# A change to a kernel

A Trainium2 kernel in raw Bass. Each change is traced through the code before it is run; then its result is given, and at the end why.

## The inputs

From the reference program:

~~~python
D_MODEL = 1024
BATCH = 1
SEQ = 512
DEPTH = 1
CHUNK = 64
EPS = 1e-6
ATTN_HEADS = 16
ATTN_KV_HEADS = 4
HEAD_DIM = 64
WINDOW = 128
WINDOW_CHUNKS = WINDOW // CHUNK
ROPE_THETA = 10000.0
Q_W = ATTN_HEADS * HEAD_DIM
KV_W = ATTN_KV_HEADS * HEAD_DIM
SSD_INNER = 2 * D_MODEL
SSD_HEAD_DIM = 64
SSD_HEADS = SSD_INNER // SSD_HEAD_DIM
SSD_GROUPS = 4
SSD_HPG = SSD_HEADS // SSD_GROUPS
SSD_STATE = 128
SSD_CONV = 4
BC_W = SSD_GROUPS * SSD_STATE
SSD_CONV_DIM = SSD_INNER + 2 * BC_W
D_FF = 2816
FFN_CONV = 3
IN_WIDTHS = (Q_W, KV_W, KV_W, SSD_INNER, SSD_CONV_DIM, SSD_HEADS, D_MODEL, D_MODEL)
D_IN = sum(IN_WIDTHS)
kernel_name = "hybrid_swa_sink_ssd_convffn_block"
_drawn_inputs = setup_inputs
def setup_inputs(seed: int = 0) -> dict:
    key = jax.random.key(seed)
    ks = jax.random.split(key, 24)
    nrm = lambda k, shape, scale: jax.random.normal(k, shape, jnp.float32) * scale
    gain = lambda k, n: 1.0 + nrm(k, (DEPTH, n), 0.05)
    dt0 = jnp.exp(jax.random.uniform(ks[6], (DEPTH, SSD_HEADS), jnp.float32,
                                     math.log(1e-3), math.log(1e-1)))
    offsets = jax.random.randint(ks[1], (BATCH, 1), 0, 4096, dtype=jnp.int32)
    return {
        "x": nrm(ks[0], (BATCH, SEQ, D_MODEL), 1.0),
        "positions": offsets + jnp.arange(SEQ, dtype=jnp.int32)[None, :],
        "mix_pre_norm": gain(ks[2], D_MODEL),
        "w_in": nrm(ks[3], (DEPTH, D_MODEL, D_IN), D_MODEL ** -0.5),
        "attn_sinks": nrm(ks[4], (DEPTH, ATTN_HEADS), 0.5),
        "ssd_conv_w": nrm(ks[5], (DEPTH, SSD_CONV, SSD_CONV_DIM), SSD_CONV ** -0.5),
        "ssd_conv_b": nrm(ks[7], (DEPTH, SSD_CONV_DIM), 0.02),
        "ssd_dt_bias": dt0 + jnp.log(-jnp.expm1(-dt0)),
        "ssd_a_log": jnp.log(jax.random.uniform(ks[8], (DEPTH, SSD_HEADS), jnp.float32, 1.0, 16.0)),
        "ssd_d": 1.0 + nrm(ks[9], (DEPTH, SSD_HEADS), 0.05),
        "ssd_norm": gain(ks[10], SSD_INNER),
        "w_attn_out": nrm(ks[11], (DEPTH, Q_W, D_MODEL), Q_W ** -0.5),
        "w_ssd_out": nrm(ks[12], (DEPTH, SSD_INNER, D_MODEL), SSD_INNER ** -0.5),
        "w_out": nrm(ks[13], (DEPTH, D_MODEL, D_MODEL), D_MODEL ** -0.5),
        "mix_post_norm": gain(ks[14], D_MODEL),
        "ffn_pre_norm": gain(ks[15], D_MODEL),
        "w_up": nrm(ks[16], (DEPTH, D_MODEL, 2 * D_FF), D_MODEL ** -0.5),
        "ffn_conv_w": nrm(ks[17], (DEPTH, FFN_CONV, 2 * D_FF), FFN_CONV ** -0.5),
        "ffn_conv_b": nrm(ks[18], (DEPTH, 2 * D_FF), 0.02),
        "w_down": nrm(ks[19], (DEPTH, D_FF, D_MODEL), D_FF ** -0.5),
        "ffn_post_norm": gain(ks[20], D_MODEL),
    }
def setup_inputs(seed=0):
    import zlib
    import numpy as np
    out = dict(_drawn_inputs(seed))
    spreads = {}
    factors = {'attn_sinks': 8.0, 'ffn_conv_b': 3.464}
    for name, (base, spread) in spreads.items():
        noise = np.random.default_rng([zlib.crc32(name.encode()), seed]).standard_normal(out[name].shape)
        drawn = base * np.exp(spread * noise) if base else spread * noise
        out[name] = __import__('jax').numpy.asarray(drawn.astype(out[name].dtype))
    for name, factor in factors.items():
        out[name] = (out[name] * factor).astype(out[name].dtype)
    return out
~~~

## The kernel

This version passes the check below. Parts that the changes do not touch are left out, as marked.

~~~python
from contextlib import ExitStack
import concourse.bass as bass
from concourse import mybir
F32 = mybir.dt.float32
F32R = mybir.dt.float32r
I32 = mybir.dt.int32
ALU = mybir.AluOpType
ACT = mybir.ActivationFunctionType
AX_X = mybir.AxisListType.X
P = 128
EPS = 1e-6
ROPE_THETA = 10000.0
# ... lines 13 to 16 left out
def hybrid_block(nc, x, positions, mix_pre_norm, w_in, attn_sinks, ssd_conv_w, ssd_conv_b, ssd_dt_bias,
                 ssd_a_log, ssd_d, ssd_norm, w_attn_out, w_ssd_out, w_out, mix_post_norm,
                 ffn_pre_norm, w_up, ffn_conv_w, ffn_conv_b, w_down, ffn_post_norm, out):
    S, D = x.shape[1], x.shape[2]
    NT, KD = S // P, D // P
# ... lines 22 to 24 left out
    QW, KW = QH * HD, HD
# ... lines 26 to 39 left out
    FF = w_down.shape[1]
    KF = FF // P
# ... lines 42 to 49 left out
    N_D = N_C2 + 3 * NG
    N_E = N_D + KD // 2
    N_F = N_E + KF
    w_in, w_at, w_so = w_in[0], w_attn_out[0], w_ssd_out[0]
    w_o, w_u, w_d = w_out[0], w_up[0], w_down[0]
    x2, out2 = x[0], out[0]
    ctx = ExitStack()
    with ctx:
        def sb(name, shape, dt=F32, where=ctx):
            return where.enter_context(nc.sbuf_tensor(name, shape, dt))
        def sem(name):
            return ctx.enter_context(nc.semaphore(name))
# ... lines 62 to 66 left out
        oT = sb("oT", [P, KD, S])
        yT = sb("yT", [P, KI, S])
        ident = sb("ident", [P, P])
        par = sb("par", [P, 2, P])
        small = sb("small", [P, 64])
# ... lines 72 to 76 left out
        prow = sb("prow", [P, 3, P], where=gctx)
# ... lines 78 to 92 left out
        rtmp = sb("rtmp", [P, QW + KW], where=gctx)
        va = sb("va", [P, NT + 1, HD], where=gctx)
        qT = sb("qT", [P, 2, S], where=gctx)
        kT = sb("kT", [P, S], where=gctx)
        conv = sb("conv", [P, 6, S], where=gctx)
        tanh_c = sb("tanh_c", [P, 2, S], where=gctx)
        b_tok = sb("b_tok", [P, S], where=gctx)
# ... lines 100 to 121 left out
        def two(v):
            return v.rearrange("p a b -> p (a b)")
        rhi = sb("rhi", [P, KF, S], F32R)
        rlo = sb("rlo", [P, KF, S], F32R)
        gt = sb("gt", [P, 2, S])
# ... lines 127 to 132 stand in the diff
        ps = ctx.enter_context(nc.psum_tensor("ps", [P, 8, 512], F32))
        S_ = {}
        for name in (
            "x_in0", "x_in1", "x_in2", "x_in3", "consts_in", "par_in", "par2_in", "posT_ok", "pool_c", "loaded0", "loaded1", "hi_done", "lo_done", "blk_done",
            "act_chain", "dve_chain", "pool_chain", "xsq", "rstd", "xn", "xT_mm", "u_plain", "uhi_ok", "u_ok", "u2_ok", "yv_zero", "parT_mm", "par_ok",
# ... lines 138 to 144 left out
            "mg_hi", "mg_lo", "mg_lo2", "res_in", "out_mm", "d_sq", "d_rstd", "d_h", "h_sq", "h_rstd", "hn_ok", "hT_mm", "h_plain", "h_hi", "h_ok",
            "up_mm", "ftap", "fconv", "ftanh", "f_ok", "fhi_ok", "flo_ok", "fpar_ok", "dn_mm", "e_sq", "e_rstd", "e_ok", "stored",
# ... lines 147 to 152 left out
        def bank(b, n=512):
            return ps[:, b, 0:n]
        def plain(t):
            return two(work[:, 2 * t:2 * t + 2, :]).rearrange("p (k c) -> p k c", k=KD)
        def tile_done(eng, G, f):
            if f % 2 == 0:
                eng.wait_ge(s["conv_mm"], G * 3 + (f // 2 + 1))
            else:
                eng.wait_ge(s["blk_done"], G * PER_G + (3 + f // 2))
# ... lines 162 to 165 left out
        def _(sp):
            def put(n, pieces):
                if n >= 2:
                    sp.wait_ge(s["lo_done"], n - 1)
                for dst, src in pieces:
                    sp.dma_start(dst, src).then_inc(loaded[n % 2], 64 // len(pieces))
            def rows_of(w, k0, nk, c0, width):
                return w[k0 * P:(k0 + nk) * P, c0:c0 + width].rearrange("(k p) n -> p k n", p=P)
            for t in range(2):
                sp.dma_start(xin[:, t, :], x2[t * P:(t + 1) * P, :]).then_inc(x_in[t], 16)
            for k in range(TAPS):
                sp.dma_start(prow[k * XT:(k + 1) * XT, 0, :], ssd_conv_w[0, k].rearrange("(t c) -> t c", c=P)).then_inc(s["par_in"], 16)
            at = TAPS * XT
            for v in (ssd_conv_b[0], mix_pre_norm[0]):
                n = v.shape[0] // P
                sp.dma_start(prow[at:at + n, 0, :], v.rearrange("(t c) -> t c", c=P)).then_inc(s["par_in"], 16)
                at += n
            sp.dma_start(posi[:, :], positions[0].rearrange("(t c) -> t c", c=P)).then_inc(s["par_in"], 16)
            for t in range(2, NT):
                sp.dma_start(xin[:, t, :], x2[t * P:(t + 1) * P, :]).then_inc(x_in[t], 16)
            def late_parameters():
                rows = ffn_conv_w[0].rearrange("k (t c) -> (k t) c", c=P)
                sp.dma_start(prow[:, 2, :], rows[0:P]).then_inc(s["par2_in"], 16)
                at = 0
                for v in (ssd_norm[0], ffn_pre_norm[0], ffn_conv_b[0]):
                    n = v.shape[0] // P
                    sp.dma_start(prow[at:at + n, 1, :], v.rearrange("(t c) -> t c", c=P)).then_inc(s["par2_in"], 16)
                    at += n
                sp.dma_start(prow[at:at + FTAPS * 2 * KF - P, 1, :], rows[P:]).then_inc(s["par2_in"], 16)
            for g in range(NG):
# ... lines 196 to 204 left out
                if g == 0:
                    for j, v in enumerate((ssd_dt_bias, ssd_a_log, ssd_d)):
                        sp.dma_start(hp[:, j, :], v[0].partition_broadcast(P)).then_inc(s["consts_in"], 16)
                    sp.dma_start(sinks[:, :], attn_sinks[0].partition_broadcast(P)).then_inc(s["consts_in"], 16)
# ... lines 209 to 227 left out
            for b in range(KD // 2):
                put(N_D + b, [(raw[b % 2].rearrange("p (k n) -> p k n", k=2), rows_of(w_o, 2 * b, 2, 0, D))])
                if b == 0:
                    sp.wait_ge(s["split_lo"], KD + KI)
                    sp.dma_start(resid, x2.rearrange("(t p) d -> p t d", p=P)).then_inc(s["res_in"], 16)
                if b == KD // 2 - 1:
                    sp.wait_ge(s["mg_lo"], KD - 2)
                    sp.dma_start(normw[:, 0, :], mix_post_norm[0].partition_broadcast(P)).then_inc(s["res_in"], 16)
                    sp.dma_start(normw[:, 1, :], ffn_post_norm[0].partition_broadcast(P)).then_inc(s["res_in"], 16)
            for j in range(KF):
# ... lines 238 to 247 stand in the diff
            def link(ins):
                chain[0] += 1
                ins.then_inc(s["pool_chain"], 1)
                pool.wait_ge(s["pool_chain"], chain[0])
            for t_, v in ((ident, 0.0), (tri, 1.0), (above_f, 1.0)):
                link(pool.memset(t_[:, :], v))
            link(pool.memset(small[:, 0:1], -0.5))
# ... lines 255 to 258 left out
            pool.affine_select(out=ident[:, :], in_=ident[:, :], compare_op=ALU.not_equal, fill=1.0, base=0,
# ... lines 260 to 264 left out
            def inverse_root(dst, ssum, scale, done):
                pool.tensor_scalar(dst, ssum, scale, EPS, ALU.mult, ALU.add).then_inc(s["pool_c"], 1)
                count[0] += 1
                pool.wait_ge(s["pool_c"], count[0])
                pool.tensor_tensor(dst, dst, small[:, 0:1], ALU.pow).then_inc(s[done], 1)
            count = [HALF + 3]
            def root_x(t):
                pool.wait_ge(s["xsq"], t + 1)
                inverse_root(small[:, 8 + t:9 + t], small[:, 4 + t:5 + t], 1.0 / D, "rstd")
# ... lines 274 to 279 left out
            link(pool.tensor_tensor(r3(w0[:, 0:NA]), small[:, 12:16].unsqueeze(2).to_broadcast([P, NT, HALF]),
                                    inv[:, :].unsqueeze(1).to_broadcast([P, NT, HALF]), ALU.mult))
            link(pool.tensor_scalar(w1[:, 0:NA], w0[:, 0:NA], 1.0 / 6.283185307179586, MAGIC, ALU.mult, ALU.add))
            link(pool.tensor_scalar(w1[:, 0:NA], w1[:, 0:NA], -MAGIC, None, ALU.add))
# ... lines 284 to 293 left out
            pool.tensor_scalar(w0[:, NA:2 * NA], w1[:, NA:2 * NA], -1.0, 1.5707963267948966, ALU.mult, ALU.add).then_inc(s["ang_ok"], 1)
# ... lines 295 to 300 left out
            def group(i, p):
# ... lines 302 to 313 left out
                for t in range(NT):
# ... lines 315 to 330 left out
                    pool.tensor_scalar(small[:, 20:21], small[:, 16:17], 1.0 / (4 * XW), EPS, ALU.mult,
                                       ALU.add).then_inc(s["pool_c"], 1)
                    pool.wait_ge(s["pool_c"], T + (base + 1))
                    pool.wait_ge(s["yn_ok"], T)
                    pool.tensor_tensor(small[:, 17:18], small[:, 20:21], small[:, 0:1], ALU.pow).then_inc(s["yrstd"], 1)
            with pool.Fori(0, NG // 2) as i:
                group(i, 0)
                group(i, 1)
            count[0] = base + NG * NT
# ... lines 340 to 355 stand in the diff
                act.wait_ge(loaded[sl], landed)
                if n_next is not None:
                    act.wait_ge(s["blk_done"], n_next)
                act.activation(whi[sl][:, 0:width] if into is None else into, raw[sl][:, 0:width], ACT.Copy).then_inc(s["hi_done"], 1)
            def square_x(t):
                act.wait_ge(x_in[t], 16)
                act.activation(junk[:, t * D:(t + 1) * D], xin[:, t, :], ACT.Square,
                               accum_out=small[:, 4 + t:5 + t]).then_inc(s["xsq"], 1)
# ... lines 364 to 369 left out
            act.wait_ge(s["parT_mm"], 2)
            NCP = (TAPS + 1) * XT
            act.activation(par[:, 0, NCP:P], ps[:, 7, NCP:P], ACT.Copy).then_inc(s["par_ok"], 1)
            act.activation(par[:, 0, 0:NCP], ps[:, 7, 0:NCP], ACT.Copy, scale=0.5).then_inc(s["par_ok"], 1)
            act.activation(small[:, 12:16], ps[:, 7, P:P + NT], ACT.Copy).then_inc(s["posT_ok"], 1)
# ... lines 375 to 379 left out
            act.wait_ge(s["parT_mm"], 4)
            act.activation(par[:, 1, 0:KI], ps[:, 3, 0:KI], ACT.Copy, scale=0.5).then_inc(s["par_ok"], 1)
            act.activation(par[:, 1, KI:NR1], ps[:, 3, KI:NR1], ACT.Copy).then_inc(s["par_ok"], 1)
            act.activation(fcw[:, :, :].rearrange("p k t -> p (k t)")[:, 0:P], ps[:, 3, NR1:NR1 + P], ACT.Copy).then_inc(s["par_ok"], 1)
# ... lines 384 to 391 left out
            def group(i, p):
# ... lines 393 to 403 left out
                def turn_y(t, first_tile, b):
                    act.activation(yT[:, bass.ds(first_tile, 4), t * P:(t + 1) * P],
                                   bank(b).rearrange("p (f c) -> p f c", f=4), ACT.Copy).then_inc(s["yT_sb"], 1)
                def tok(f):
                    act.wait_ge(s["tok_mm"], G * 5 + (f + 1))
                    if f == 0:
                        act.activation(b_tok[:, :], bank(0), ACT.Copy).then_inc(s["tok_sb"], 1)
# ... lines 411 to 421 left out
                for t in range(NT):
                    if t < NT - 1:
                        act.wait_ge(s["qkv_mm"], G * (NT - 1) + (t + 1))
                    else:
                        act.wait_ge(s["blk_done"], G * PER_G + 2)
# ... lines 427 to 429 left out
                    act.activation(va[0:64, t, :], ps[0:64, t, vc], ACT.Copy).then_inc(s["va_ok"], 1)
                    act.activation(va[64:128, t + 1, :], ps[64:128, t, vc], ACT.Copy).then_inc(s["va_ok"], 1)
                    act.activation(qkv_sb[:, t, :], bank(t, QKV), ACT.Copy).then_inc(s["qkv_sb"], 1)
# ... lines 433 to 457 left out
                act.activation(dec[:, :, :, :].rearrange("p a t h -> p (a t h)"), bank(3, 3 * NT * SH), ACT.Exp).then_inc(s["decay_ok"], 1)
# ... lines 459 to 464 left out
                for t in range(NT):
# ... lines 466 to 487 left out
                    else:
                        act.wait_ge(s["blk_done"], G * PER_G + PER_G)
                    act.wait_ge(s["zg_ok"], T)
                    act.wait_ge(s["wsq"], T)
                    act.activation(tanh_z[:, :], bank(t % 2), ACT.Tanh, scale=0.5).then_inc(s["ztanh"], 1)
# ... lines 493 to 496 left out
                    act.activation(pT[:, :, :].rearrange("p h l -> p (h l)"), bank(4), ACT.Copy).then_inc(s["pT_sb"], 1)
                    act.wait_ge(s["o_mm"], T + 1)
                    act.activation(oT[:, bass.ds(G * 2, 2), t * P:(t + 1) * P],
                                   bank(4, 2 * P).rearrange("p (f c) -> p f c", f=2), ACT.Copy, scale=0.5).then_inc(s["o_sb"], 1)
                    act.wait_ge(s["w_ok"], T + 1)
                    act.activation(tanh_z[:, :], yv[:, :], ACT.Square, accum_out=small[:, 16:17]).then_inc(s["wsq"], 1)
# ... lines 503 to 507 left out
            for k in range(KD):
                act.activation(rhi[:, KD + k, :], oT[:, k, :], ACT.Copy).then_inc(s["split_hi"], 1)
            act.wait_ge(s["yT_mm"], NG * NT + 1)
            act.activation(yT[:, KI - 4:KI, (NT - 1) * P:S], bank(7).rearrange("p (f c) -> p f c", f=4), ACT.Copy).then_inc(s["yT_sb"], 1)
# ... lines 512 to 514 left out
            def gate_a(i, first=False):
# ... lines 516 to 518 left out
                for m in range(2):
                    if m == 0:
                        act.wait_ge(s["ga_mm"], i + 1)
                    else:
                        act.wait_ge(s["blk_done"], n + 1)
                    act.wait_ge(s["at_ok"], i * 2)
                    act.activation(tga[m], bank(m), ACT.Tanh, scale=0.5).then_inc(s["ga_tanh"], 1)
# ... lines 526 to 530 left out
            act.wait_ge(s["blk_done"], N_C2)
            for k in range(KD, KI):
                act.activation(rhi[:, k, :], yT[:, k, :], ACT.Copy, scale=par[:, 1, SN + k:SN + k + 1]).then_inc(s["split_hi"], 1)
            with act.Fori(0, NG // 2) as i:
                for q in range(6):
# ... lines 536 to 538 left out
                    if j == 0:
                        for m in range(2):
                            if m == 0:
                                act.wait_ge(s["gb_mm"], i * 2 + (r + 1))
                            else:
                                act.wait_ge(s["blk_done"], n + 1)
                            act.wait_ge(s["so_ok"], i * 4 + 2 * r)
                            act.activation(tga[m], bank(4 + m), ACT.Tanh, scale=0.5).then_inc(s["gb_tanh"], 1)
            act.wait_ge(s["blk_done"], N_D - 2)
            for k in range(KD):
                act.wait_ge(s["so_ok"], k + 1)
                act.activation(uhi[:, k, :], oT[:, k, :], ACT.Copy).then_inc(s["mg_hi"], 1)
# ... lines 551 to 553 left out
                act.wait_ge(s["h_plain"], t + 1)
                act.activation(uhi[:, :, t * P:(t + 1) * P], plain(t), ACT.Copy).then_inc(s["h_hi"], 1)
            def out_square(t):
                if t < NT - 1:
# ... lines 558 to 568 stand in the diff
                act.activation(two(work[:, 2 * t:2 * t + 2, :]), resid[:, t, :], ACT.Copy,
                               scale=small[:, 36 + t:37 + t]).then_inc(s["hn_ok"], 1)
            for b in range(1, KD // 2):
                hi_of(N_D + b)
            hi(0, 64 * (N_E // 2 + 1), N_D, into=ahead_hi[0])
# ... lines 574 to 589 stand in the diff
                hi(q, 64 * (N_E // 2 + 2), N_E - 1 + q)
            def up(i, first=False):
                for q in range(2):
                    n = i * 2 + (N_E + q)
# ... lines 594 to 596 left out
                    for v in range(2):
                        if v == 0:
                            act.wait_ge(s["up_mm"], J + 1)
                        else:
                            act.wait_ge(s["blk_done"], n + 1)
                        act.activation(work[:, v, :], bank(2 * q + v), ACT.Identity, scale=fpar[:, q, FTAPS - 1, v:v + 1],
                                       bias=fpar[:, q, FTAPS, v:v + 1]).then_inc(s["ftap"], 1)
                    if not first:
                        hi(q, 64 * (i + ((N_E + q + 2) // 2 + 1)), n + 1)
                    act.wait_ge(s["fconv"], J + 1)
                    act.activation(work[:, 2, :], work[:, 0, :], ACT.Tanh).then_inc(s["ftanh"], 1)
                    act.wait_ge(s["f_ok"], J + 1)
                    act.activation(rhi[:, bass.ds(J, 1), :], work[:, 3:4, :], ACT.Copy).then_inc(s["fhi_ok"], 1)
            up(0, True)
            with act.Fori(1, KF // 2) as i:
# ... lines 612 to 624 stand in the diff
            def link(ins):
                links["n"] += 1
                ins.then_inc(s["dve_chain"], 1)
                dve.wait_ge(s["dve_chain"], links["base"] + links["n"])
            def lo(sl, done, width=BLK, h=None, into=None):
                dve.wait_ge(s["hi_done"], done)
# ... lines 631 to 638 left out
            dve.wait_ge(s["par_in"], 16 * 7)
            link(dve.tensor_copy(rtmp[0:NT, 0:P], posi[:, :]))
            def weigh(t, turned, weight, done):
                dve.wait_ge(s[turned], t + 1)
                dve.tensor_tensor(plain(t), two(ps[:, 2 * t:2 * t + 2, :]).rearrange("p (k c) -> p k c", k=KD),
                                  weight.unsqueeze(2).to_broadcast([P, KD, P]), ALU.mult).then_inc(s[done], 1)
            def rest(t, hi_name, done, n=KD):
                dve.wait_ge(s[hi_name], t + 1)
                c = slice(t * P, (t + 1) * P)
                dve.tensor_tensor(ulo[:, 0:n, c], plain(t)[:, 0:n, :], uhi[:, 0:n, c].bitcast(F32), ALU.subtract).then_inc(s[done], 1)
            for t in range(NT + 2):
                if t < NT:
                    dve.wait_ge(s["rstd"], t + 1)
                    dve.tensor_scalar(xin[:, t, :], xin[:, t, :], small[:, 8 + t:9 + t], None, ALU.mult).then_inc(s["xn"], 1)
# ... lines 653 to 671 left out
            def group(i, p):
# ... lines 673 to 686 left out
                def silu(f):
                    dve.wait_ge(s["tanhed"], G * 6 + (f + 1))
                    dve.scalar_tensor_tensor(out=conv[:, f, :], in0=tanh_c[:, f % 2, :], scalar=1.0, in1=conv[:, f, :],
                                             op0=ALU.add, op1=ALU.mult).then_inc(s["silu_ok"], 1)
# ... lines 691 to 723 left out
                link(dve.tensor_scalar(dtw[:, 3, :], dtw[:, 2, :], 2.0, None, ALU.add))
# ... lines 725 to 728 left out
                for d in range(15, 1, -2):
                    link(dve.scalar_tensor_tensor(out=dtw[:, 3, :], in0=dtw[:, 3, :], scalar=1.0 / d, in1=dtw[:, 5, :],
                                                  op0=ALU.add, op1=ALU.mult))
                link(dve.scalar_tensor_tensor(out=dtw[:, 3, :], in0=dtw[:, 3, :], scalar=1.0, in1=dtw[:, 4, :],
                                              op0=ALU.add, op1=ALU.mult))
                link(dve.tensor_scalar(dtw[:, 0, :], dtw[:, 0, :], 0.0, None, ALU.max))
                dts = dt_s[:, :, :].rearrange("p t h -> p (t h)")
                link(dve.scalar_tensor_tensor(out=dts, in0=dtw[:, 3, :], scalar=2.0, in1=dtw[:, 0, :], op0=ALU.mult, op1=ALU.add))
# ... lines 737 to 754 left out
                def norm_y(T):
                    dve.wait_ge(s["yrstd"], T + 1)
                    dve.tensor_scalar(yv[:, :], yv[:, :], small[:, 17:18], 0.5, ALU.mult, ALU.mult).then_inc(s["yn_ok"], 1)
                for t in range(NT):
# ... lines 759 to 766 stand in the diff
                            m = decay_m[:, 4 * q:4 * q + 4, :]
                            dve.tensor_tensor(m, m, cb_m[:, :].unsqueeze(1).to_broadcast([P, 4, P]), ALU.mult).then_inc(s["m_ok"], 1)
                    def times_dt():
                        dve.wait_ge(s["y_mm"], T)
                        if t == 0:
# ... lines 772 to 778 stand in the diff
                    mx = sm[:, 1, :].rearrange("p (a b) -> p a b", a=2)
                    if t == 0:
                        link(dve.memset(sc[0:64, :, :, 64:P], MASKED))
                    link(dve.tensor_reduce(sm[:, 0, :].rearrange("p (a b) -> p a b", a=2), sc, AX_X, ALU.max))
                    link(dve.tensor_tensor(sm[:, 1, :], sm[:, 0, :], sinkg[:, :], ALU.max))
                    dve.wait_ge(s["pT_mm"], T)
                    link(dve.tensor_tensor(pr[:, :, :, 0:P], sc, mx.unsqueeze(3).to_broadcast([P, 2, 2, P]), ALU.subtract))
                    dve.tensor_tensor(probs[:, :, P:P + 1], sinkg[:, :].unsqueeze(2), sm[:, 1, :].unsqueeze(2),
                                      ALU.subtract).then_inc(s["smx"], 1)
# ... lines 788 to 799 stand in the diff
                    dve.scalar_tensor_tensor(out=zg[:, :], in0=tanh_z[:, :], scalar=1.0, in1=bank(t % 2),
                                             op0=ALU.add, op1=ALU.mult).then_inc(s["zg_ok"], 1)
                    dve.wait_ge(s["y_mm"], T + 1)
                    dve.wait_ge(s["xd_ok"], T + 1)
                    if t:
                        link(dve.tensor_tensor(h8(yv[:, :]), h8(bank(6)), heads(dec[:, 1, t, :], SH, HD), ALU.mult))
                        dve.tensor_tensor(yv[:, :], yv[:, :], bank(5), ALU.add).then_inc(s["y_done"], 1)
                        dve.wait_ge(s["y_done"], T + 1)
                        link(dve.tensor_tensor(yv[:, :], yv[:, :], xd[:, :], ALU.add))
                    else:
                        dve.wait_ge(s["yT_mm"], G * NT + 1)
                        dve.tensor_tensor(yv[:, :], bank(6), xd[:, :], ALU.add).then_inc(s["y_done"], 1)
# ... lines 812 to 814 left out
                    if t < NT - 1:
                        dve.wait_ge(s["st_mm"], G * (NT - 1) + (t + 1))
                        if t == 0:
                            dve.tensor_copy(state[:, :], bank(7)).then_inc(s["st_ok"], 1)
                        else:
                            link(dve.tensor_tensor(h8(state[:, :]), h8(state[:, :]), heads(dec[:, 2, t, :], SH, HD), ALU.mult))
                            dve.tensor_tensor(state[:, :], state[:, :], bank(7), ALU.add).then_inc(s["st_ok"], 1)
# ... lines 822 to 829 left out
            for k in range(KD):
                dve.wait_ge(s["split_hi"], k + 1)
                dve.tensor_tensor(rlo[:, KD + k, :], oT[:, k, :], rhi[:, KD + k, :].bitcast(F32), ALU.subtract).then_inc(s["split_lo"], 1)
# ... lines 833 to 838 left out
            def gate_a(i, first=False):
# ... lines 840 to 843 left out
                for m in range(2):
# ... lines 845 to 847 left out
                    else:
                        dve.wait_ge(s["blk_done"], n + 2)
                    dve.scalar_tensor_tensor(out=oT[:, bass.ds(i * 2 + m, 1), :], in0=gt[:, m:m + 1, :], scalar=1.0,
                                             in1=ps[:, 2 + m:3 + m, :], op0=ALU.add, op1=ALU.mult).then_inc(s["at_ok"], 1)
# ... lines 852 to 857 left out
            with dve.Fori(0, NG // 2) as i:
                links["n"], links["base"] = 0, i * 4 + before
                for q in range(6):
# ... lines 861 to 863 left out
                    if j == 2:
                        for m in range(2):
# ... lines 866 to 868 left out
                            else:
                                dve.wait_ge(s["blk_done"], n + 1)
                            link(dve.scalar_tensor_tensor(out=tga[m], in0=tga[m], scalar=1.0, in1=bank(6 + m),
                                                          op0=ALU.add, op1=ALU.mult))
                            o_ = oT[:, bass.ds(i * 4 + (2 * r + m), 1), :]
                            dve.tensor_tensor(o_, o_, gt[:, m:m + 1, :], ALU.add).then_inc(s["so_ok"], 1)
            links["n"], links["base"] = before + 4 * (NG // 2), 0
            for k in range(KD - 2, KD):
                dve.wait_ge(s["mg_hi"], k + 1)
                dve.tensor_tensor(ulo[:, k, :], oT[:, k, :], uhi[:, k, :].bitcast(F32), ALU.subtract).then_inc(s["mg_lo2"], 1)
            for b in range(1, KD // 2):
# ... lines 880 to 903 stand in the diff
            weigh_h(3)
            rest_h(3)
            for q in range(2):
                lo(q, N_E + 3 + q)
            before = links["n"]
            UP_LINKS = 2 * 4
            def up(i, first=False):
                links["n"], links["base"] = 0, i * UP_LINKS + before
                for q in range(2):
                    J = i * 2 + q
                    n = J + N_E
                    for v in range(2):
                        dve.tensor_copy(fpar[:, q, :, v:v + 1], fcw[:, :, bass.ds(J + KF * v, 1)]).then_inc(s["fpar_ok"], 1)
                    for v in range(2):
                        dve.wait_ge(s["ftap"], J * 2 + (v + 1))
                        for k in range(FTAPS - 2, -1, -1):
                            sh = FTAPS - 1 - k
                            ins = dve.scalar_tensor_tensor(out=work[:, v, sh:], in0=ps[:, 2 * q + v, 0:S - sh],
                                                           scalar=fpar[:, q, k, v:v + 1], in1=work[:, v, sh:], op0=ALU.mult, op1=ALU.add)
# ... lines 923 to 927 left out
                    link(dve.scalar_tensor_tensor(out=work[:, 2, :], in0=work[:, 2, :], scalar=1.0, in1=work[:, 0, :],
                                                  op0=ALU.add, op1=ALU.mult))
                    dve.wait_ge(s["flo_ok"], J)
                    dve.tensor_tensor(work[:, 3, :], work[:, 2, :], work[:, 1, :], ALU.mult).then_inc(s["f_ok"], 1)
                    dve.wait_ge(s["fhi_ok"], J + 1)
                    dve.tensor_tensor(rlo[:, bass.ds(J, 1), :], work[:, 3:4, :], rhi[:, bass.ds(J, 1), :].bitcast(F32),
# ... lines 934 to 937 left out
            up(0, True)
            with dve.Fori(1, KF // 2) as i:
                up(i)
# ... lines 941 to 952 stand in the diff
                return w.rearrange("p (k n) -> p k n", k=k)
            def features(b, sl, m, acts, first=True, last=True, span=slice(0, S), split=None):
                hi_, lo_ = (tiles(w, KD) for w in split or (whi[sl][:, :], wlo[sl][:, :]))
                for k in range(KD):
                    ah, al = acts(k)
                    c = slice(m * P, (m + 1) * P)
                    pe.matmul(bank(b)[:, span], hi_[:, k, c], ah[:, span], start=first and k == 0, stop=False)
                    pe.matmul(bank(b)[:, span], hi_[:, k, c], al[:, span], start=False, stop=False)
                    ins = pe.matmul(bank(b)[:, span], lo_[:, k, c], ah[:, span], start=False, stop=last and k == KD - 1)
# ... lines 962 to 967 left out
                return uhi[:, k, :], ulo[:, k, :]
            def turn_tile(t, src, done):
                for k in range(KD):
# ... lines 971 to 987 stand in the diff
            pe.transpose(ps[:, 3, NR1:NR1 + P], prow[:, 2, :], ident[:, :]).then_inc(s["parT_mm"], 1)
            def turn_y(b):
                for f in range(4):
                    ins = pe.transpose(ps[:, b, f * P:(f + 1) * P], yv[:, f * P:(f + 1) * P], ident[:, :])
                ins.then_inc(s["yT_mm"], 1)
            def group(i, p):
# ... lines 994 to 999 left out
                for h in range(2):
                    sl = block_ready(h)
                    wh, wl = (w[sl][:, 0:4 * QKV].rearrange("p (k n) -> p k n", k=4) for w in (whi, wlo))
                    for t in range(NT):
# ... lines 1004 to 1009 left out
                        for k in range(4):
                            ins = tokens(bank(t, QKV), uhi[:, 4 * h + k, c], ulo[:, 4 * h + k, c], wh[:, k, :], wl[:, k, :],
                                         h == 0 and k == 0, h == 1 and k == 3)
                        if t == NT - 1:
                            ins.then_inc(s["blk_done"], 1)
                        elif h == 1:
# ... lines 1016 to 1020 left out
                def conv_tiles(j):
                    sl = block_ready(j)
                    for m in range(2):
# ... lines 1024 to 1032 left out
                        features(4 + f % 4, sl, m, u).then_inc(s["conv_mm"] if m == 0 else s["blk_done"], 1)
# ... lines 1034 to 1061 left out
                for t in range(NT):
# ... lines 1063 to 1070 left out
                    for q in range(2):
# ... lines 1072 to 1074 left out
                        pe.matmul(bank(2 + q), above[:, :], seg_lo[:, q, :], start=False, stop=True).then_inc(s["seg_mm"], 1)
# ... lines 1076 to 1080 left out
                    pe.matmul(bank(6, P), conv[:, 0, c], conv[:, 1, c], start=True, stop=True).then_inc(s["cb_mm"], 1)
# ... lines 1082 to 1100 left out
                    def z_tile(halves=range(2)):
# ... lines 1102 to 1108 left out
                        for h in halves:
# ... lines 1110 to 1114 left out
                            if t == NT - 1:
                                ins.then_inc(s["blk_done"], 1)
# ... lines 1117 to 1143 left out
                    if t < NT - 1:
# ... lines 1145 to 1149 left out
                        pe.matmul(bank(7), b_tok[:, c], xdtd[:, :], start=True, stop=True).then_inc(s["st_mm"], 1)
# ... lines 1151 to 1166 left out
            def gate_a(i, first=False):
# ... lines 1168 to 1171 left out
                features(1, 0, 1, u).then_inc(s["blk_done"], 1)
# ... lines 1173 to 1183 left out
                features(3, 1, 1, o).then_inc(s["blk_done"], 1)
# ... lines 1185 to 1190 left out
            with pe.Fori(0, NG // 2) as i:
                for q in range(6):
                    r, j = divmod(q, 3)
                    pe.wait_ge(s["lo_done"], i * 6 + (N_C2 + q + 1))
                    if j == 0:
                        pe.wait_ge(s["gb_tanh"], i * 4 + 2 * r)
                        features(4, q % 2, 0, u).then_inc(s["gb_mm"], 1)
                        features(5, q % 2, 1, u).then_inc(s["blk_done"], 1)
                    elif j == 1:
# ... lines 1200 to 1202 left out
                        features(7, q % 2, 1, y, True, False).then_inc(s["blk_done"], 1)
                    else:
                        pe.wait_ge(s["split_lo"], KD + KI)
                        y = lambda k: (rhi[:, KD + k, :], rlo[:, KD + k, :])
# ... lines 1207 to 1216 stand in the diff
                                     wh[:, k, 512 * h:512 * h + 512], wl[:, k, 512 * h:512 * h + 512],
                                     b == 0 and k == 0, b == n - 1 and k == 1)
                    return ins
                def ready(b):
                    pe.wait_ge(s["lo_done"], n0 + b + 1)
# ... lines 1222 to 1241 stand in the diff
            order = range(NT)
            def turn_h(t):
                pe.wait_ge(s["hn_ok"], t + 1)
                turn_tile(t, two(work[:, 2 * t:2 * t + 2, :]), "hT_mm")
# ... lines 1246 to 1252 stand in the diff
            all_tokens(KD // 2, N_D, uhi, ulo, merged_ok, bank_ok, "out_mm", between)
            half = slice(0, S // 2), slice(S // 2, S)
            for q in range(2):
                pe.wait_ge(s["lo_done"], N_E + q + 1)
# ... lines 1257 to 1264 stand in the diff
                features(2 * q + 1, q, 1, u, span=half[1], split=(ahead_hi[q], ahead_lo[q])).then_inc(s["blk_done"], 1)
            def up(i):
                for q in range(2):
                    J = i * 2 + q
                    pe.wait_ge(s["lo_done"], J + (N_E + 1))
                    pe.wait_ge(s["f_ok"], J - 1)
                    features(2 * q, q, 0, u).then_inc(s["up_mm"], 1)
                    features(2 * q + 1, q, 1, u).then_inc(s["blk_done"], 1)
            with pe.Fori(1, KF // 2) as i:
                up(i)
            order = (3, 2, 0, 1)
            def bank_ok(b):
                if b < 4:
                    pe.wait_ge(s["f_ok"], KF - 1 + b // 2)
            all_tokens(KF // 2, N_F, rhi, rlo, lambda k: pe.wait_ge(s["flo_ok"], k), bank_ok, "dn_mm")
# ... lines 1280 to 1302 left out
~~~

## The check

Each version is built for the chip and then run in the instruction-level simulator with its race detector on. The run must end, and the outputs must be finite and agree with the reference within bounds. A version can fail by a data race, a semaphore race, a deadlock, NaN or inf, wrong values, a read of memory that it has not written, or a refusal by the build. The simulator fills memory that was never written with NaN and refuses most reads of bytes that still belong to an earlier tile.

## Change 1, to the kernel above

~~~diff
--- before.py
+++ after.py
@@ -127,6 +127,7 @@
         tga = [gt[:, m, :] for m in range(2)]
         resid = xin
         work = yT[:, 8:16, :]
+        squares = two(oT[:, 6:8, :])
         ahead_hi = [two(rhi[:, KF - 8 + 4 * q:KF - 4 + 4 * q, :]) for q in range(2)]
         ahead_lo = [two(rlo[:, KF - 8 + 4 * q:KF - 4 + 4 * q, :]) for q in range(2)]
         normw = oT[:, 0:4, :].rearrange("p a b -> p (a b)").rearrange("p (w d) -> p w d", w=2)
@@ -238,10 +239,13 @@
                 put(N_E + j, [(wide(j % 2)[:, :, h * P:(h + 1) * P], rows_of(w_u, 0, KD, FF * h + P * j, P)) for h in range(2)])
             for b in range(KF // 2):
                 put(N_F + b, [(raw[b % 2].rearrange("p (k n) -> p k n", k=2), rows_of(w_d, 2 * b, 2, 0, D))])
-            for t in range(NT):
+            for t in range(NT - 1):
                 sp.wait_ge(s["e_ok"], t + 1)
-                sp.dma_start(out2[t * P:(t + 1) * P, :], work[:, 2 * t:2 * t + 2, :].rearrange("p a b -> p (a b)")).then_inc(s["stored"], 16)
-            sp.wait_ge(s["stored"], 16 * NT)
+                sp.dma_start(out2[t * P:(t + 1) * P, :], two(work[:, 2 * t:2 * t + 2, :])).then_inc(s["stored"], 16)
+            for h in range(2):
+                sp.wait_ge(s["e_ok"], NT + h)
+                sp.dma_start(out2[S - P:S, 512 * h:512 * h + 512], work[:, 2 * NT - 2 + h, :]).then_inc(s["stored"], 16)
+            sp.wait_ge(s["stored"], 16 * (NT + 1))
         @block.gpsimd
         def _(pool):
             chain = [0]
@@ -340,16 +344,22 @@
             for k in range(KD - 2):
                 pool.wait_ge(s["mg_hi"], k + 1)
                 pool.tensor_tensor(ulo[:, k, :], oT[:, k, :], uhi[:, k, :].bitcast(F32), ALU.subtract).then_inc(s["mg_lo"], 1)
-            for a in (0, 2):
-                for t in (a, a + 1):
+            for name, t in (("d", 0), ("d", 1), ("h", 0), ("h", 1), ("d", 2), ("h", 2), ("d", 3), ("h", 3)):
+                if name == "d":
                     pool.wait_ge(s["d_sq"], t + 1)
                     inverse_root(small[:, 28 + t:29 + t], small[:, 24 + t:25 + t], 1.0 / D, "d_rstd")
-                for t in (a, a + 1):
+                else:
                     pool.wait_ge(s["h_sq"], t + 1)
                     inverse_root(small[:, 36 + t:37 + t], small[:, 32 + t:33 + t], 1.0 / D, "h_rstd")
-            for t in range(NT):
+            for t in range(NT - 1):
                 pool.wait_ge(s["e_sq"], t + 1)
-                inverse_root(small[:, 44 + t:45 + t], small[:, 40 + t:41 + t], 1.0 / D, "e_rstd")
+                inverse_root(small[:, 48 + t:49 + t], small[:, 40 + t:41 + t], 1.0 / D, "e_rstd")
+            c = 48 + NT - 1
+            pool.wait_ge(s["e_sq"], NT)
+            link(pool.tensor_scalar(small[:, c:c + 1], small[:, 39 + NT:40 + NT], 1.0 / D, EPS, ALU.mult, ALU.add))
+            pool.wait_ge(s["e_sq"], NT + 1)
+            link(pool.tensor_scalar(small[:, c:c + 1], small[:, 40 + NT:41 + NT], 1.0 / D, small[:, c:c + 1], ALU.mult, ALU.add))
+            pool.tensor_tensor(small[:, c:c + 1], small[:, c:c + 1], small[:, 0:1], ALU.pow).then_inc(s["e_rstd"], 1)
         @block.scalar
         def _(act):
             def hi(sl, landed, n_next, width=BLK, into=None):
@@ -558,11 +568,11 @@
                     act.wait_ge(s["out_mm"], t + 1)
                 else:
                     act.wait_ge(s["blk_done"], N_E)
-                act.activation(two(work[:, 2 * t:2 * t + 2, :]), two(ps[:, 2 * t:2 * t + 2, :]), ACT.Square,
+                act.activation(squares, two(ps[:, 2 * t:2 * t + 2, :]), ACT.Square,
                                accum_out=small[:, 24 + t:25 + t]).then_inc(s["d_sq"], 1)
             def h_square(t):
                 act.wait_ge(s["d_h"], t + 1)
-                act.activation(two(work[:, 2 * t:2 * t + 2, :]), resid[:, t, :], ACT.Square,
+                act.activation(squares, resid[:, t, :], ACT.Square,
                                accum_out=small[:, 32 + t:33 + t]).then_inc(s["h_sq"], 1)
             def h_norm(t):
                 act.wait_ge(s["h_rstd"], t + 1)
@@ -574,16 +584,18 @@
             out_square(0)
             hi(1, 64 * (N_E // 2 + 1), N_D, into=ahead_hi[1])
             out_square(1)
-            for t in range(2):
-                h_square(t)
-                h_norm(t)
+            h_square(0)
+            h_norm(0)
+            h_square(1)
             out_square(2)
+            h_norm(1)
             h_hi(0)
+            h_square(2)
             h_hi(1)
             out_square(3)
-            for t in range(2, NT):
-                h_square(t)
-                h_norm(t)
+            h_norm(2)
+            h_square(3)
+            h_norm(3)
             h_hi(2)
             h_hi(3)
             for q in range(2):
@@ -612,13 +624,17 @@
                 up(i)
             for b in range(2, KF // 2):
                 hi_of(N_F + b)
-            for t in range(NT):
-                if t < NT - 1:
-                    act.wait_ge(s["dn_mm"], t + 1)
+            for t in range(NT - 1):
+                act.wait_ge(s["dn_mm"], t + 1)
+                act.activation(squares, two(ps[:, 2 * t:2 * t + 2, :]), ACT.Square,
+                               accum_out=small[:, 40 + t:41 + t]).then_inc(s["e_sq"], 1)
+            for h in range(2):
+                if h == 0:
+                    act.wait_ge(s["dn_mm"], NT)
                 else:
                     act.wait_ge(s["blk_done"], N_F + KF // 2)
-                act.activation(two(work[:, 2 * t:2 * t + 2, :]), two(ps[:, 2 * t:2 * t + 2, :]), ACT.Square,
-                               accum_out=small[:, 40 + t:41 + t]).then_inc(s["e_sq"], 1)
+                act.activation(squares[:, 0:512], bank(2 * NT - 2 + h), ACT.Square,
+                               accum_out=small[:, 39 + NT + h:40 + NT + h]).then_inc(s["e_sq"], 1)
         @block.vector
         def _(dve):
             links = {"n": 0, "base": 0}
@@ -759,8 +775,8 @@
                     T = G * NT + t
                     dve.wait_ge(s["cb_mm"], T + 1)
                     dve.tensor_tensor(cb_m[:, :], bank(6, P), tri[:, :], ALU.mult).then_inc(s["cbm_ok"], 1)
-                    def mask_decays():
-                        for q in range(2):
+                    def mask_decays(quads):
+                        for q in quads:
                             dve.wait_ge(s["lexp"], T * 2 + (q + 1))
                             if q == 0:
                                 dve.wait_ge(s["cbm_ok"], T + 1)
@@ -772,7 +788,8 @@
                             dve.wait_ge(s["tok_sb"], G * 5 + 5)
                         dve.tensor_tensor(h8(xdt[:, :]), h8(x_tok[:, t, :]), heads(dt_s[:, t, :], SH, HD), ALU.mult).then_inc(s["xdt_ok"], 1)
                     if t == 0:
-                        mask_decays()
+                        mask_decays(range(2))
+                        times_dt()
                     dve.wait_ge(s["s_mm"], T + 1)
                     sc = ps[:, 4:6, 0:2 * P].rearrange("p a (b k) -> p a b k", b=2)
                     pr = probs[:, :, :].rearrange("p (a b) k -> p a b k", a=2)
@@ -788,12 +805,14 @@
                     if t:
                         norm_y(T - 1)
                     if t:
-                        mask_decays()
-                    times_dt()
+                        mask_decays((0,))
                     dve.wait_ge(s["sexp"], T + 1)
                     link(dve.tensor_reduce(sm[:, 2, :], probs[:, :, :], AX_X, ALU.add))
                     link(dve.reciprocal(sm[:, 3, :], sm[:, 2, :]))
                     dve.tensor_tensor(probs[:, :, 0:P], probs[:, :, 0:P], heads(sm[:, 3, :], QH, P), ALU.mult).then_inc(s["p_ok"], 1)
+                    if t:
+                        mask_decays((1,))
+                        times_dt()
                     if t == NT - 1:
                         lo_next(6, BLK if p else 4 * QKV)
                     dve.wait_ge(s["ztanh"], T + 1)
@@ -880,24 +899,31 @@
                 lo((N_D + b) % 2, N_D + b + 1)
             lo(0, N_E + 1, h=ahead_hi[0], into=ahead_lo[0])
             dve.wait_ge(s["res_in"], 48)
+            def out_weighted(t):
+                if t < NT - 1:
+                    dve.wait_ge(s["out_mm"], t + 1)
+                else:
+                    dve.wait_ge(s["blk_done"], N_E)
+                link(dve.tensor_tensor(two(work[:, 2 * t:2 * t + 2, :]), two(ps[:, 2 * t:2 * t + 2, :]), normw[:, 0, :], ALU.mult))
             def residual(t):
                 dve.wait_ge(s["d_rstd"], t + 1)
-                wt = two(work[:, 2 * t:2 * t + 2, :])
-                link(dve.scalar_tensor_tensor(out=wt, in0=two(ps[:, 2 * t:2 * t + 2, :]), scalar=small[:, 28 + t:29 + t],
-                                              in1=normw[:, 0, :], op0=ALU.mult, op1=ALU.mult))
-                dve.tensor_tensor(resid[:, t, :], resid[:, t, :], wt, ALU.add).then_inc(s["d_h"], 1)
+                dve.scalar_tensor_tensor(out=resid[:, t, :], in0=two(work[:, 2 * t:2 * t + 2, :]), scalar=small[:, 28 + t:29 + t],
+                                         in1=resid[:, t, :], op0=ALU.mult, op1=ALU.add).then_inc(s["d_h"], 1)
             def weigh_h(t):
                 weigh(t, "hT_mm", par[:, 1, KI:KI + KD], "h_plain")
             def rest_h(t):
                 rest(t, "h_hi", "h_ok")
-            residual(0)
-            residual(1)
+            for t in range(2):
+                out_weighted(t)
+                residual(t)
             lo(1, N_E + 2, h=ahead_hi[1], into=ahead_lo[1])
+            out_weighted(2)
             weigh_h(0)
+            residual(2)
             weigh_h(1)
             rest_h(0)
             rest_h(1)
-            residual(2)
+            out_weighted(3)
             residual(3)
             weigh_h(2)
             rest_h(2)
@@ -941,12 +967,24 @@
             links["n"], links["base"] = before + UP_LINKS * (KF // 2), 0
             for b in range(2, KF // 2):
                 lo((N_F + b) % 2, N_F + b + 1)
-            for t in range(NT):
+            for t in range(NT - 1):
+                wt = two(work[:, 2 * t:2 * t + 2, :])
+                dve.wait_ge(s["dn_mm"], t + 1)
+                link(dve.tensor_tensor(wt, two(ps[:, 2 * t:2 * t + 2, :]), normw[:, 1, :], ALU.mult))
                 dve.wait_ge(s["e_rstd"], t + 1)
-                wt = two(work[:, 2 * t:2 * t + 2, :])
-                link(dve.scalar_tensor_tensor(out=wt, in0=two(ps[:, 2 * t:2 * t + 2, :]), scalar=small[:, 44 + t:45 + t],
-                                              in1=normw[:, 1, :], op0=ALU.mult, op1=ALU.mult))
-                dve.tensor_tensor(wt, wt, resid[:, t, :], ALU.add).then_inc(s["e_ok"], 1)
+                dve.scalar_tensor_tensor(out=wt, in0=wt, scalar=small[:, 48 + t:49 + t], in1=resid[:, t, :],
+                                         op0=ALU.mult, op1=ALU.add).then_inc(s["e_ok"], 1)
+            t = NT - 1
+            for h in range(2):
+                if h == 0:
+                    dve.wait_ge(s["dn_mm"], NT)
+                else:
+                    dve.wait_ge(s["blk_done"], N_F + KF // 2)
+                link(dve.tensor_tensor(work[:, 2 * t + h, :], bank(2 * t + h), normw[:, 1, 512 * h:512 * h + 512], ALU.mult))
+            dve.wait_ge(s["e_rstd"], NT)
+            for h in range(2):
+                dve.scalar_tensor_tensor(out=work[:, 2 * t + h, :], in0=work[:, 2 * t + h, :], scalar=small[:, 48 + t:49 + t],
+                                         in1=resid[:, t, 512 * h:512 * h + 512], op0=ALU.mult, op1=ALU.add).then_inc(s["e_ok"], 1)
         @block.tensor
         def _(pe):
             def tiles(w, k):
@@ -971,17 +1009,16 @@
                     ins = pe.transpose(ps[:, 2 * t + k // 4, (k % 4) * P:(k % 4 + 1) * P], src[:, k * P:(k + 1) * P], ident[:, :])
                 ins.then_inc(s[done], 1)
             pe.wait_ge(s["pool_c"], HALF + 1)
+            pe.wait_ge(s["par_in"], 16 * 7)
+            pe.transpose(ps[:, 7, 0:P], prow[:, 0, :], ident[:, :]).then_inc(s["parT_mm"], 1)
+            pe.wait_ge(s["dve_chain"], 3)
+            pe.transpose(ps[:, 7, P:P + NT], rtmp[0:NT, 0:P], ident[0:NT, 0:NT]).then_inc(s["parT_mm"], 1)
             for t in range(NT):
                 pe.wait_ge(s["xn"], t + 1)
                 if t == NT - 1:
                     pe.wait_ge(s["par_ok"], 2)
                     pe.wait_ge(s["posT_ok"], 1)
                 turn_tile(t, xin[:, t, :], "xT_mm")
-                if t == 0:
-                    pe.wait_ge(s["par_in"], 16 * 7)
-                    pe.transpose(ps[:, 7, 0:P], prow[:, 0, :], ident[:, :]).then_inc(s["parT_mm"], 1)
-                    pe.wait_ge(s["dve_chain"], 3)
-                    pe.transpose(ps[:, 7, P:P + NT], rtmp[0:NT, 0:P], ident[0:NT, 0:NT]).then_inc(s["parT_mm"], 1)
             pe.wait_ge(s["par2_in"], 16 * 5)
             pe.wait_ge(s["u_plain"], 2)
             pe.transpose(ps[:, 3, 0:NR1], prow[0:NR1, 1, :], ident[0:NR1, 0:NR1]).then_inc(s["parT_mm"], 1)
@@ -1207,10 +1244,10 @@
                         features(6, q % 2, 0, y, False, True).then_inc(s["so_mm"], 1)
                         features(7, q % 2, 1, y, False, True).then_inc(s["blk_done"], 1)
             def all_tokens(n, n0, acts_hi, acts_lo, tile_ok, bank_ok, done, between=lambda t, b: None):
-                def part(b, k, t):
+                def part(b, k, t, halves=range(2)):
                     wh, wl = tiles(whi[b % 2][:, :], 2), tiles(wlo[b % 2][:, :], 2)
                     c = slice(t * P, (t + 1) * P)
-                    for h in range(2):
+                    for h in halves:
                         if b == 0 and k == 0:
                             bank_ok(2 * t + h)
                         ins = tokens(bank(2 * t + h), acts_hi[:, 2 * b + k, c], acts_lo[:, 2 * b + k, c],
@@ -1222,20 +1259,27 @@
                     tile_ok(2 * b + 2)
                 for b in range(n - 2):
                     ready(b)
-                    for k in range(2):
-                        for t in order:
+                    for t in order:
+                        for k in range(2):
                             ins = part(b, k, t)
                     ins.then_inc(s["blk_done"], 1)
-                for t, b in ((0, n - 2), (1, n - 2), (0, n - 1), (1, n - 1), (2, n - 2), (2, n - 1), (3, n - 2), (3, n - 1)):
+                for t, b in ((0, n - 2), (1, n - 2), (0, n - 1), (1, n - 1), (2, n - 2), (2, n - 1)):
                     if t == 0:
                         ready(b)
                     for k in range(2):
                         ins = part(b, k, t)
-                    if t == NT - 1:
-                        ins.then_inc(s["blk_done"], 1)
-                    elif b == n - 1:
+                    if b == n - 1:
                         ins.then_inc(s[done], 1)
                     between(t, b)
+                for h in range(2):
+                    for b in (n - 2, n - 1):
+                        for k in range(2):
+                            ins = part(b, k, NT - 1, (h,))
+                        if h == 1:
+                            ins.then_inc(s["blk_done"], 1)
+                    if h == 0:
+                        ins.then_inc(s[done], 1)
+                        between(NT - 1, n - 1)
             def bank_ok(b):
                 if b >= 6:
                     pe.wait_ge(s["so_ok"], KD)
@@ -1246,7 +1290,7 @@
             def between(t, b):
                 if (t, b) == (NT - 2, KD // 2 - 1):
                     turn_h(0)
-                if (t, b) == (NT - 1, KD // 2 - 2):
+                if (t, b) == (NT - 1, KD // 2 - 1):
                     turn_h(1)
             def merged_ok(k):
                 pe.wait_ge(s["mg_lo"] if k <= KD - 2 else s["mg_lo2"], k if k <= KD - 2 else k - (KD - 2))
@@ -1257,8 +1301,8 @@
                 pe.wait_ge(s["h_ok"], NT // 2)
                 for m in range(2):
                     features(2 * q + m, q, m, u, span=half[0], split=(ahead_hi[q], ahead_lo[q]))
-                    if m != q:
-                        turn_h(NT // 2 + q)
+                    if q == 0:
+                        turn_h(NT // 2 + m)
             for q in range(2):
                 pe.wait_ge(s["h_ok"], NT)
                 features(2 * q, q, 0, u, span=half[1], split=(ahead_hi[q], ahead_lo[q])).then_inc(s["up_mm"], 1)
~~~

### Trace

1. The hunks, in order.
 - `squares = two(oT[:, 6:8, :])` is a new alias, 1024 columns wide.
 - SP stores the last token tile as two halves, with `e_ok` up to NT+1 and `stored` to 16*(NT+1).
 - Pool reorders the d/h roots, moves the e roots to `small` columns 48..51, and sums two partial squares for the last tile.
 - ACT sends all Square outputs to `squares`, reorders the h work and splits the last e square.
 - DVE splits `mask_decays`, moves `times_dt`, and adds `out_weighted`, which reads PSUM banks 2t and 2t+1. The final loop likewise multiplies by the norm weight early.
 - PE moves the parameter transposes to the front, swaps the k/t order, splits the last tile by halves and moves `turn_h`.

2. Does `squares` overwrite live `oT` tiles 6 and 7? ACT's own uhi copies read them. DVE reads them for k = 6, 7 and signals `mg_lo2`. PE waits through `tile_ok(2 * b + 2)`; at b = 3 that is `merged_ok(8)`, so `mg_lo2` >= 2, and only afterwards does it signal `out_mm` = 1. `out_square(0)` waits for `out_mm` 1, which closes this. `normw` occupies tiles 0..3, disjoint from 6 and 7.

3. The stores: with NT = 4, full tiles wait for `e_ok` 1, 2, 3 and the halves for 4 and 5. DVE signals three times and then twice. `stored` gets 5 increments of 16 = 80 = 16*(NT+1). The counts agree.

4. Pool roots: `e_sq` gets three full tiles, then two halves into columns 43 and 44 (39+NT+h). Pool reads 43 at `e_sq` 4 and 44 at 5. Column 51 goes through `link` twice before the pow, and the scalars are an immediate with a `[P, 1]` operand in SBUF. Column 44 is no longer a root destination. Any other uses of 48..51 would lie in lines left out; nothing else printed uses them.

5. Is there a cycle in the d/h order?
 - Pool takes d0, d1, h0, h1, d2, h2, d3, h3.
 - ACT issues out squares 0 and 1, h_square 0, h_norm 0, h_square 1, out square 2, h_norm 1, h_hi 0, h_square 2, h_hi 1, out square 3, h_norm 2, h_square 3, h_norm 3.
 - DVE's `residual(2)` needs `d_rstd` 3, hence out square 2, which needs `out_mm` 3; PE signals that without needing turn 0.
 - `weigh_h(1)` needs turn 1, which PE reaches after half 0 of tile 3; that needs h_norm 1, hence `residual(1)`, already issued.
 - `out_weighted(3)` needs `blk_done` N_E, after turn 1.
 - `weigh_h(2)` needs turn 2, which PE issues after `h_ok` 2, signalled before `out_weighted(3)`.
 
 No cycle appears.

6. PE counts: `done` is signalled after tiles 0, 1, 2 and after half 0 of tile 3, giving 4. `blk_done` is signalled at h == 1 for both b, so two increments as before. For the last e square, h = 0 waits for `dn_mm` 4 (bank 6) and h = 1 for the final `blk_done` (bank 7). Both match the banks finished.

7. Attention hunk: for t > 0, quad 0 precedes the probability sum and quad 1 and `times_dt` follow `p_ok`. Signals `m_ok` keep their order. At t = 0, `times_dt` waits for `y_mm` T and `tok_sb`, which come from earlier work as printed. The PE and ACT order between these points is left out, so no cycle can be shown. The parameter transposes need `par_in` and `dve_chain` 3; the printed posi copy stands ahead of the xn loop, and bank 7 is still guarded by `par_ok` and `posT_ok` before tile 3 is turned.

8. `out_weighted(t)` against `out_square(t)`: are the two PSUM reads ordered? ACT does `act.wait_ge(s["out_mm"], t + 1)` and reads `ps[:, 2 * t:2 * t + 2, :]`. DVE now does `dve.wait_ge(s["out_mm"], t + 1)` and reads the same two banks. Before, DVE read them only after `d_rstd`, which follows Pool's `d_sq` wait and thus ACT's Square. That chain now guards only `residual`, which reads `work`. At t = 0 both engines are released by `out_mm` = 1 on banks 0 and 1, all four quadrants, with no semaphore between them. At t = 3 both wait for `blk_done` N_E on banks 6 and 7. The Trainium skill's PSUM page says two different engines on one bank and quadrant collide, a ScalarE read with a VectorE read included, with an error and wrong data. Nothing printed closes this.

9. The final loop repeats it: ACT's e square and DVE's `normw[:, 1, :]` multiply both wait for `dn_mm` t+1 and read banks 2t, 2t+1. The last tile's halves do the same on banks 6 and 7. The other printed pairs are ordered: `ftap` before DVE reads up banks, `ztanh` before DVE reads `bank(t % 2)`.

10. Are successive writes of `squares` ordered? `out_square(0)` and `out_square(1)` are separated on ACT by a `hi` copy and a wait for `out_mm` 2, neither of which waits for `d_sq` 1. The three e squares are likewise back to back. The unchanged code waits for its own `wsq` before rewriting `tanh_z`, and gave `junk` a slice per tile. The skill calls ACT's queue strict FIFO, but DVE measurements there show issue order alone is no completion fence. Nobody reads `squares`, so values cannot suffer; a detector that counts same-engine write pairs would still report it.

11. The DVE chains: `out_weighted` is linked before `residual` reads `work`, and `h_norm` overwrites that slice only after `d_h`. The final multiply is linked before its in-place update. Values hold.

12. Weighing: counts, values and dependencies hold. The outstanding faults are both unordered accesses: first the ACT and DVE reads of banks 0 and 1 released by one `out_mm` value, then the repeated `squares` writes. The bank conflict is likely on nearly any schedule, since both engines wait for the same count. The forecast is a data race by PSUM bank conflict; the main doubt is whether the detector reports two reads.

Verdict before the run: it fails with a data race (chance of passing: 30 in 100).

### Result

The version failed with a data race.

~~~text
PsumBankConflict: PSUM bank conflict (core 0): Activation READ(ps) and the earlier DVE READ(ps) both use PSUM bank 0, partitions 0-31, and nothing orders them: the earlier instruction is DVE instruction #688 and engine Activation is only synchronized with DVE instructions through #686.
Prior Instruction I-3203 : DVE TensorTensor wait:S[out_mm]>=1 out=[dt.float32@yT_set+4096:[[8192, 128], [1, 1024]]] in=[dt.float32@ps_set:[[4096, 128], [1, 1024]], dt.float32@oT_set:[[4096, 128], [1, 1024]]] op=AluOpType.mult  update:S[dve_chain]++1
Current Instruction I-1635 : ACT Activation wait:S[out_mm]>=1 out=[dt.float32@oT_set+3072:[[4096, 128], [1, 1024]], dt.float32@small_set+24:[[64, 128], [1, 1]]] in=[dt.float32@ps_set:[[4096, 128], [1, 1024]], 0, 1, 0] func=ActivationFunctionType.Square  update:S[d_sq]++1
~~~

## Trying a fix

Step 8 found this: DVE's #688 `normw` multiply and ACT's Square read bank 0 on `out_mm` >= 1; ACT knows DVE only through #686. Step 9 names the repeat on `dn_mm`. DVE must wait for `d_sq` and `e_sq`; step 10's `squares` rewrites get waits too.

~~~diff
--- before.py
+++ after.py
@@ -565,4 +565,7 @@
                 act.activation(uhi[:, :, t * P:(t + 1) * P], plain(t), ACT.Copy).then_inc(s["h_hi"], 1)
             def out_square(t):
+                act.wait_ge(s["d_sq"], t)
+                if t > 1:
+                    act.wait_ge(s["h_sq"], t)
                 if t < NT - 1:
                     act.wait_ge(s["out_mm"], t + 1)
@@ -572,4 +575,5 @@
                                accum_out=small[:, 24 + t:25 + t]).then_inc(s["d_sq"], 1)
             def h_square(t):
+                act.wait_ge(s["d_sq"], max(t + 1, 2))
                 act.wait_ge(s["d_h"], t + 1)
                 act.activation(squares, resid[:, t, :], ACT.Square,
@@ -627,4 +631,5 @@
             for t in range(NT - 1):
                 act.wait_ge(s["dn_mm"], t + 1)
+                act.wait_ge(s["e_sq"], t)
                 act.activation(squares, two(ps[:, 2 * t:2 * t + 2, :]), ACT.Square,
                                accum_out=small[:, 40 + t:41 + t]).then_inc(s["e_sq"], 1)
@@ -634,4 +639,5 @@
                 else:
                     act.wait_ge(s["blk_done"], N_F + KF // 2)
+                act.wait_ge(s["e_sq"], NT - 1 + h)
                 act.activation(squares[:, 0:512], bank(2 * NT - 2 + h), ACT.Square,
                                accum_out=small[:, 39 + NT + h:40 + NT + h]).then_inc(s["e_sq"], 1)
@@ -901,8 +907,5 @@
             dve.wait_ge(s["res_in"], 48)
             def out_weighted(t):
-                if t < NT - 1:
-                    dve.wait_ge(s["out_mm"], t + 1)
-                else:
-                    dve.wait_ge(s["blk_done"], N_E)
+                dve.wait_ge(s["d_sq"], t + 1)
                 link(dve.tensor_tensor(two(work[:, 2 * t:2 * t + 2, :]), two(ps[:, 2 * t:2 * t + 2, :]), normw[:, 0, :], ALU.mult))
             def residual(t):
@@ -970,5 +973,5 @@
             for t in range(NT - 1):
                 wt = two(work[:, 2 * t:2 * t + 2, :])
-                dve.wait_ge(s["dn_mm"], t + 1)
+                dve.wait_ge(s["e_sq"], t + 1)
                 link(dve.tensor_tensor(wt, two(ps[:, 2 * t:2 * t + 2, :]), normw[:, 1, :], ALU.mult))
                 dve.wait_ge(s["e_rstd"], t + 1)
@@ -977,8 +980,5 @@
             t = NT - 1
             for h in range(2):
-                if h == 0:
-                    dve.wait_ge(s["dn_mm"], NT)
-                else:
-                    dve.wait_ge(s["blk_done"], N_F + KF // 2)
+                dve.wait_ge(s["e_sq"], NT + h)
                 link(dve.tensor_tensor(work[:, 2 * t + h, :], bank(2 * t + h), normw[:, 1, 512 * h:512 * h + 512], ALU.mult))
             dve.wait_ge(s["e_rstd"], NT)
~~~

Each DVE multiply now follows the Square on its banks, yet still precedes the wait for the root. ACT's added waits count only Squares issued earlier on ACT, and out squares 2 and 3 depend only on DVE work issued before their multiplies, so no cycle appears. The last tile's counts are 4 and 5. The remaining risk is a later fault that the first one hid, such as a use of `small` 48..51 in lines left out. Chance of passing: 77 in 100.

The patched version passed the check.

The pass confirms that the patched lines order DVE's multiplies behind ACT's Squares; the patched version was not run on a chip. It cures the fault and gives up the overlap of those two reads, while the multiply still precedes the root's wait. The final loop is mended too. The ACT waits around `squares` were not tested alone, so their need is unproven; from t = 1 on, `h_square`'s wait repeats order that `d_h` already carries.

## Why change 1 failed

The deciding rule is on the Trainium skill's PSUM page: two engines may not access one bank and quadrant at once, two reads included. Before the change DVE read these banks only after `d_rstd`, which Pool raises after `d_sq`; `e_rstd` and `e_sq` did the same in the final loop. By that page an overlap on trn2 raises `PSUM_COLLISION` and mostly returns wrong data, so a chip is exposed whenever the reads coincide (not run).

The trace in hindsight. The forecast before the run was right, and step 8 decided it. Recounted, the numbers of steps 3, 4 and 6 hold: five stores give 80, `e_sq` reaches 5, and PE signals `out_mm` four times.

Step 12's doubt whether two reads are reported is settled: they are. Step 9's pairs on `dn_mm` and `blk_done` were not reached by the failing run; they are the same fault by the code, and the patched version orders them too.

Step 10's repeated `squares` writes were not reported before the run stopped. The patched version orders them with waits on `d_sq`, `h_sq` and `e_sq`, so whether the detector objects to them stays open.

Steps 4 and 7 rested partly on left-out lines and said so. Step 1's "all Square outputs" is too wide: only the d, h and e squares go to `squares`, while those of `xin` and `yv` still go to `junk` and `tanh_z`.

To carry over. When a change moves a PSUM read ahead of the semaphore that carried another engine's completed read of the same bank, check that some other wait still orders the two reads; a shared producer count does not. Two reads by ScalarE and VectorE of one bank and quadrant need an order, in either direction.
